# A change to a kernel

A Trainium2 kernel in Tile. Each change is traced through the code before it is run; then its result is given, and at the end why.

## The inputs

From the reference program:

~~~python
D_MODEL = 2048
BATCH = 1
SEQ = 512
DEPTH = 1
CHUNK = 64
D_MIX = D_MODEL
D_REC = D_MIX // 2
REC_BLOCKS = 8
REC_BLOCK_W = D_REC // REC_BLOCKS
CONV_W = 4
LRU_C = 8.0
D_ATT = D_MIX - D_REC
HEAD_DIM = 128
N_HEADS = D_ATT // HEAD_DIM
Q_BLOCK = 128
D_FF = -(-8 * D_MODEL // (3 * 256)) * 256
D_IN = 2 * D_REC + 3 * D_ATT + N_HEADS
EPS = 1e-6
kernel_name = "hymba_rglru_fox_adaln_block"
_drawn_inputs = setup_inputs
def setup_inputs(seed: int = 0) -> dict:
    key = jax.random.key(seed)
    ks = jax.random.split(key, 24)
    f32 = jnp.float32
    nrm = lambda k, shape, s: jax.random.normal(k, shape, f32) * s
    a0 = jax.random.uniform(ks[10], (DEPTH, D_REC), f32, 0.9, 0.999)
    return {
        'x': jax.random.normal(ks[0], (BATCH, SEQ, D_MODEL), f32),
        'c': jax.random.normal(ks[1], (BATCH, D_MODEL), f32),
        'w_ada': nrm(ks[2], (DEPTH, D_MODEL, 6 * D_MODEL), 0.5 * D_MODEL ** -0.5),
        'b_ada': nrm(ks[3], (DEPTH, 6 * D_MODEL), 0.02),
        'g_mix': 1.0 + nrm(ks[4], (DEPTH, D_MODEL), 0.02),
        'w_in': nrm(ks[5], (DEPTH, D_MODEL, D_IN), D_MODEL ** -0.5),
        'conv_w': nrm(ks[6], (DEPTH, CONV_W, D_REC), CONV_W ** -0.5),
        'conv_b': nrm(ks[7], (DEPTH, D_REC), 0.02),
        'w_gate_a': nrm(ks[8], (DEPTH, REC_BLOCKS, REC_BLOCK_W, REC_BLOCK_W), REC_BLOCK_W ** -0.5),
        'b_gate_a': nrm(ks[9], (DEPTH, D_REC), 0.02),
        'w_gate_x': nrm(ks[11], (DEPTH, REC_BLOCKS, REC_BLOCK_W, REC_BLOCK_W), REC_BLOCK_W ** -0.5),
        'b_gate_x': nrm(ks[12], (DEPTH, D_REC), 0.02),
        'lru_logit': jnp.log(a0) - jnp.log1p(-a0),
        'b_forget': 2.0 + nrm(ks[13], (DEPTH, N_HEADS), 0.5),
        'g_q': 1.0 + nrm(ks[14], (DEPTH, HEAD_DIM), 0.02),
        'g_k': 1.0 + nrm(ks[15], (DEPTH, HEAD_DIM), 0.02),
        'g_out_rec': 1.0 + nrm(ks[16], (DEPTH, D_REC), 0.02),
        'g_out_att': 1.0 + nrm(ks[17], (DEPTH, D_ATT), 0.02),
        'w_out': nrm(ks[18], (DEPTH, D_MIX, D_MODEL), D_MIX ** -0.5),
        'g_ffn': 1.0 + nrm(ks[19], (DEPTH, D_MODEL), 0.02),
        'w_up': nrm(ks[20], (DEPTH, D_MODEL, 2 * D_FF), D_MODEL ** -0.5),
        'w_down': nrm(ks[21], (DEPTH, D_FF, D_MODEL), D_FF ** -0.5),
    }
def setup_inputs(seed=0):
    import zlib
    import numpy as np
    out = dict(_drawn_inputs(seed))
    spreads = {}
    factors = {'g_mix': 8.0,
     'conv_b': 5.128,
     'b_gate_a': 25.655,
     'b_gate_x': 24.035,
     'g_q': 8.0,
     'g_k': 8.0,
     'g_out_rec': 25.243,
     'g_out_att': 24.831,
     'g_ffn': 8.0}
    for name, (base, spread) in spreads.items():
        noise = np.random.default_rng([zlib.crc32(name.encode()), seed]).standard_normal(out[name].shape)
        drawn = base * np.exp(spread * noise) if base else spread * noise
        out[name] = __import__('jax').numpy.asarray(drawn.astype(out[name].dtype))
    for name, factor in factors.items():
        out[name] = (out[name] * factor).astype(out[name].dtype)
    return out
~~~

## The kernel

This version passes the check below. Parts that the changes do not touch are left out, as marked.

~~~python
from contextlib import ExitStack
import concourse.bass as bass
import concourse.tile as tile
from concourse import mybir
from concourse.masks import make_identity
from concourse._compat import with_exitstack
F32 = mybir.dt.float32
F32R = mybir.dt.float32r
AF = mybir.ActivationFunctionType
ALU = mybir.AluOpType
AX = mybir.AxisListType
P = 128
D = 2048
S = 512
KT = D // P
NT = S // P
D_REC = 1024
NB = 8
NH = 8
DFF = 5632
FT = DFF // P
EPS = 1e-6
LRU_C = 8.0
GELU_C = 0.044715
GELU_S = 0.7978845608028654
HEAD_DIM = 128
NEG = -1.0e30
SH1, SC1, GT1, SH2, SC2, GT2 = range(6)
V_BADA, V_GMIX, V_GFFN = 0, 96, 112
V_CW, V_CB, V_BA, V_BX, V_LAM, V_GREC, V_GATT, V_GQ, V_GK = 128, 160, 168, 176, 184, 192, 200, 208, 209
NVEC = 210
AHEAD = 2000
RAW = 2
EVAC = 2500
MIX_STEPS = (12, 13, 14, 15)
FORGET_STEP = 4
MIXREC_STEPS = (1, 4)
R1STEP = (7, 9)
T_STEPS = ((10, 11, 13, 15), (0, 4, 9, 15))
YR0_AHEAD = 80
CARRY = (0, 0, 1, 1, 1, 3, 6)
WO_ADA = 5
H_ADA = (3, 4, 7, 10, 14)
HS_STEPS = (6, 7, 8, 9)
ADA_LATE = -300
SPILL_LATE = -900
PARTS = [24, 20]
HS = S // 2
NP = KT // 2
STD = 2
def R(ap):
    return ap.bitcast(F32R)
@with_exitstack
def block_kernel(ctx, tc, xT, crow, adaT, vecs, bfr, w1, wyr, wqkv0, wqkv, wgate, wout, wup0, wups, wdown, outT):
    nc = tc.nc
    PSUM = bass.MemoryType.PSUM
    cp = ctx.enter_context(tc.tile_pool(name="cp", bufs=1))
    wp = ctx.enter_context(tc.tile_pool(name="wp", bufs=3))
    ap_ = ctx.enter_context(tc.tile_pool(name="ap", bufs=2))
    pgp = ctx.enter_context(tc.tile_pool(name="pgp", bufs=1))
    sp = ctx.enter_context(tc.tile_pool(name="sp", bufs=4))
    psa = ctx.enter_context(tc.tile_pool(name="psa", bufs=4, space=PSUM))
    psm = ctx.enter_context(tc.tile_pool(name="psm", bufs=4, space=PSUM))
    drp = ctx.enter_context(tc.tile_pool(name="drp", bufs=1, space=bass.MemoryType.DRAM))
    TAGS = {"h": 32, "b": 16, "c": 16, "d": 4}
    def page(name, tag, shape=None):
        return pgp.tile(shape or [P, S], F32, tag=tag, name=name, bufs=TAGS[tag])
    def acc(name):
        return psa.tile([P, S], F32, tag="acc", name=name)
    def misc(name):
        return psm.tile([P, S], F32, tag="misc", name=name, bufs=3)
    def rgp(name):
        return psm.tile([P, S], F32, tag="rg", name=name, bufs=1)
    def small(w, name, bufs=4):
        return sp.tile([P, w], F32, tag=f"s{w}_{bufs}", name=name, bufs=bufs)
    c_b = cp.tile([P, D], F32, name="c_b")
    vec = cp.tile([P, NVEC], F32, name="vec")
    with tc.high_priority(offset=100000):
        cr = wp.tile([P, 2048], F32, tag="raw", name="cr", bufs=RAW)
        nc.sync.dma_start(out=cr[:1, 1024:2048], in_=crow[:, 1024:2048])
        nc.sync.dma_start(out=c_b[:, :1024], in_=crow[:, :1024].broadcast_to([P, 1024]))
        one = cp.tile([P, P], F32, name="ones")
        nc.vector.memset(one, 1.0)
        nc.scalar.activation(c_b[:, :1024], c_b[:, :1024], AF.Silu)
        for q in (2, 3):
            cs = slice(q * 512, (q + 1) * 512)
            pc = acc(f"cps{q}")
            nc.tensor.matmul(pc, lhsT=one[:1, :], rhs=cr[:1, cs], start=True, stop=True)
            nc.scalar.activation(c_b[:, cs], pc, AF.Silu)
        nc.sync.dma_start(out=vec, in_=vecs)
    ident = cp.tile([P, P], F32, name="ident")
    make_identity(nc, ident)
    ones = one
    mhalf = cp.tile([P, 8], F32, name="mhalf")
    nc.gpsimd.memset(mhalf, -0.5)
    dmask = cp.tile([P, P], F32, name="dmask")
# ... lines 97 to 99 left out
    ident_r = cp.tile([P, P], F32, name="ident_r")
    dmask_r = cp.tile([P, P], F32, name="dmask_r")
    nc.scalar.activation(R(ident_r), ident, AF.Copy)
    nc.scalar.activation(R(dmask_r), dmask, AF.Copy)
    triu = cp.tile([P, P], F32, name="triu")
    nc.gpsimd.affine_select(out=triu, in_=ones, pattern=[[1, P]], compare_op=ALU.is_ge,
                            fill=0.0, base=0, channel_multiplier=-1)
    bfb = cp.tile([P, NH], F32, name="bfb")
    nc.sync.dma_start(out=bfb, in_=bfr.broadcast_to([P, NH]))
    def vcol(base, i=0):
        return vec[:, base + i:base + i + 1]
    ada_acc = [cp.tile([P, 2, KT], F32, name=f"ada_acc{j}") for j in range(6)]
    mods = [cp.tile([P, KT], F32, name=f"mod{j}") for j in range(6)]
    def ada_block(j, i):
        for hf in range(2):
            t = ap_.tile([P, 1024], F32, tag="ada", name=f"ada{j}_{i}_{hf}")
            nc.sync.dma_start(out=t, in_=adaT[j * KT + i, :, hf * 1024:(hf + 1) * 1024])
            cs = c_b[:, hf * 1024:(hf + 1) * 1024]
            ac = ada_acc[j][:, hf, i:i + 1]
            nc.vector.scalar_tensor_tensor(out=t, in0=t, scalar=1.0, in1=cs, op0=ALU.mult, op1=ALU.mult, accum_out=ac)
    def ada_fast(j, i):
        for hf in range(2):
            cs = slice(hf * 1024, (hf + 1) * 1024)
            if hf:
                t = pgp.tile([P, 1024], F32, tag="qk", name=f"adf{j}_{i}", bufs=2)
            else:
                t = ap_.tile([P, 1024], F32, tag="ada", name=f"ada{j}_{i}")
            nc.sync.dma_start(out=t, in_=adaT[j * KT + i, :, cs])
            nc.vector.scalar_tensor_tensor(out=t, in0=t, scalar=1.0, in1=c_b[:, cs],
                                           op0=ALU.mult, op1=ALU.mult, accum_out=ada_acc[j][:, hf, i:i + 1])
    def ada_fin(j):
        nc.vector.tensor_add(mods[j], ada_acc[j][:, 0, :], ada_acc[j][:, 1, :])
        nc.vector.tensor_add(mods[j], mods[j], vec[:, V_BADA + j * KT:V_BADA + (j + 1) * KT])
    pending = []
    tail_lo = []
    def ada_some(n):
        with tc.high_priority(offset=ADA_LATE), tc.issue_after(tail_lo[-1]):
            for _ in range(n):
                if pending:
                    pending.pop(0)()
    def queue_ada(j, fin=None):
        for i in range(KT):
            pending.append(lambda j=j, i=i: ada_block(j, i))
        last = pending.pop()
        def tail():
            last()
            ada_fin(j)
            if fin:
                fin()
        pending.append(tail)
    def split_to(src, name, tag):
        hi, lo = page(name + "h", tag), page(name + "l", tag)
        nc.scalar.activation(R(hi), src, AF.Copy)
        nc.vector.tensor_sub(R(lo), src, hi)
        return hi, lo
    def wsplit(raw_ap, n, name):
        hi = wp.tile([P, 1024], F32, tag="whi", name=name + "h")
        lo = wp.tile([P, 1024], F32, tag="wlo", name=name + "l")
        nc.scalar.activation(R(hi[:, :n]), raw_ap, AF.Copy)
        tail_lo.append(nc.vector.tensor_sub(R(lo[:, :n]), raw_ap, hi[:, :n]).ins)
        return hi, lo
    def mm(ps, l, r, start, stop):
        nc.tensor.matmul(ps, lhsT=R(l), rhs=R(r), start=start, stop=stop)
    def stream(src, kts, width, name, raw_hook=None, ahead=AHEAD):
        for q in range(len(kts) // 4):
            with tc.high_priority(offset=ahead):
                raw = wp.tile([P, 2048], F32, tag="raw", name=f"{name}r{q}", bufs=RAW)
                nc.sync.dma_start(out=raw[:, :4 * width], in_=src[kts[q * 4] // 4])
            if raw_hook:
                raw_hook(q, raw)
            for hf in range(2):
                with tc.high_priority(offset=ahead):
                    hi, lo = wsplit(raw[:, hf * 2 * width:(hf + 1) * 2 * width], 2 * width, f"{name}{q}_{hf}")
                for k2 in range(2):
                    yield kts[q * 4 + hf * 2 + k2], hi[:, k2 * width:(k2 + 1) * width], lo[:, k2 * width:(k2 + 1) * width]
    def fm_group(src, kts, act, name, width=512, ps=None, hooks=None, **kw):
        nf = width // P
        if ps is None:
            ps = [acc(f"{name}p{f}") for f in range(nf)]
        for n, (kt, hi, lo) in enumerate(stream(src, kts, width, name, **kw)):
            ah, al = act[kt]
            for f in range(nf):
                fs = slice(f * P, (f + 1) * P)
                st, en = n == 0, n == len(kts) - 1
                mm(ps[f], hi[:, fs], ah, st, False)
                mm(ps[f], hi[:, fs], al, False, False)
                mm(ps[f], lo[:, fs], ah, False, en)
            for fn in hooks.get(n, ()) if hooks else ():
                fn()
        return ps
    def tm_group(src, act, name, width, hooks=None, **kw):
        ps = [acc(f"{name}p{t}") for t in range(NT)]
        for n, (kt, hi, lo) in enumerate(stream(src, list(range(KT)), width, name, **kw)):
# ... lines 193 to 201 left out
        return ps
    def rms_rstd(ssum, out, n, inv=None):
        nc.gpsimd.tensor_scalar(out=out, in0=ssum, scalar1=1.0 / n, scalar2=EPS, op0=ALU.mult, op1=ALU.add)
        if inv is not None:
            nc.gpsimd.tensor_copy(out=inv, in_=out)
        nc.gpsimd.tensor_tensor(out, out, mhalf[:, :out.shape[-1]], ALU.pow)
        if inv is not None:
            nc.gpsimd.tensor_mul(inv, inv, out)
    def rstd_parts(ssq, n, name, inv=None, times=None, bank=None):
        tok = small(NT, name + "t")
        bank = bank or rgp
        def sums():
            ps = bank(name + "a")
            for t in range(NT):
                nc.tensor.matmul(ps[:, t:t + 1], lhsT=ssq[:, t * P:(t + 1) * P], rhs=ones[:, 0:1], start=True, stop=True)
            nc.vector.tensor_copy(out=tok, in_=ps[:, :NT])
            rms_rstd(tok, tok, n, inv)
            if times is not None:
                nc.gpsimd.tensor_mul(tok, tok, times)
        def spread():
            pb = bank(name + "b")
            for t in range(NT):
                nc.tensor.matmul(pb[:, t * P:(t + 1) * P], lhsT=tok[:, t:t + 1].broadcast_to([P, P]), rhs=ident,
                                 start=True, stop=True)
            out = cp.tile([P, S], F32, name=name, tag="rstd_b", bufs=2)
            nc.scalar.activation(out, pb, AF.Copy)
            return out
        return sums, spread
    def rstd_bcast(*a, **kw):
        sums, spread = rstd_parts(*a, **kw)
        sums()
        return spread()
    def square_acc(ssq, src, first, name, tag):
        if first:
            nc.scalar.activation(ssq, src, AF.Square)
        else:
            sq = page(name, tag)
            nc.scalar.activation(sq, src, AF.Square)
            nc.vector.tensor_add(ssq, ssq, sq)
    def log1p_exp(dst, z, w, name):
        e = small(w, name + "e", 2)
        s = small(w, name + "s", 2)
        q = small(w, name + "q", 2)
        nc.scalar.activation(e, z, AF.Abs)
        nc.scalar.activation(e, e, AF.Exp, scale=-1.0)
        nc.vector.tensor_scalar_add(s, e, 2.0)
        nc.vector.reciprocal(s, s)
        nc.vector.tensor_mul(s, s, e)
        nc.vector.tensor_mul(q, s, s)
        nc.vector.tensor_scalar(out=dst, in0=q, scalar1=2.0 / 15.0, scalar2=2.0 / 13.0, op0=ALU.mult, op1=ALU.add)
        for k in (11, 9, 7, 5, 3, 1):
            nc.vector.tensor_mul(dst, dst, q)
            nc.vector.tensor_scalar_add(dst, dst, 2.0 / k)
        nc.vector.tensor_mul(dst, dst, s)
    ssq_x = cp.tile([P, S], F32, name="ssq_x", tag="ssq", bufs=2)
    bg = cp.tile([P, KT], F32, name="bg")
    nc.vector.tensor_scalar_add(bg, vec[:, V_BADA + SC1 * KT:V_BADA + (SC1 + 1) * KT], 1.0)
    def load_x(kt, name):
        t = ap_.tile([P, S], F32, tag="x", name=f"{name}{kt}", bufs=2)
        nc.sync.dma_start(out=t, in_=xT[kt])
        return t
    A = []
# ... lines 264 to 266 left out
    def w1_loads(kt):
        ada_fast(SC1, kt)
        xt = page(f"x{kt}", "b")
        nc.sync.dma_start(out=xt, in_=xT[kt])
        xs.append(xt)
        raws = [page(f"w1r{kt}_{i}", "d") for i in range(2)]
        for i in range(2):
            nc.sync.dma_start(out=raws[i], in_=w1[kt][:, i * 512:(i + 1) * 512])
        return xt, raws
    for kt in range(KT):
# ... lines 277 to 281 left out
        a = cp.tile([P, 1], F32, name=f"A{kt}")
# ... lines 283 to 287 left out
        nc.scalar.activation(R(h), xt, AF.Copy, scale=a)
        nc.vector.scalar_tensor_tensor(out=R(l), in0=xt, scalar=a, in1=h, op0=ALU.mult, op1=ALU.subtract)
        hp.append((h, l))
        wh = wp.tile([P, 1024], F32, tag="whi", name=f"w1h{kt}")
        wl = wp.tile([P, 1024], F32, tag="wlo", name=f"w1l{kt}")
# ... lines 293 to 302 left out
    xr = [None] * 8
    for f in (4, 5, 6, 7, 0, 1, 2, 3):
# ... lines 305 to 309 left out
        xd = drp.tile([P, S], F32, name=f"xrd{f}")
        with tc.high_priority(offset=SPILL_LATE):
            nc.sync.dma_start(out=xd, in_=t)
        xr[f] = xd
    rstd_x = rstd_bcast(ssq_x, D, "rstd_x", bank=acc)
    hs_ = []
    sh1 = []
    def make_h(kt):
        s1 = cp.tile([P, 1], F32, name=f"sh1_{kt}")
        nc.vector.scalar_tensor_tensor(out=s1, in0=ada_acc[SH1][:, 0, kt:kt + 1], scalar=ada_acc[SH1][:, 1, kt:kt + 1],
                                       in1=vcol(V_BADA + SH1 * KT, kt), op0=ALU.add, op1=ALU.add)
        sh1.append(s1)
        t = xs[kt]
        nc.vector.scalar_tensor_tensor(out=t, in0=t, scalar=A[kt], in1=rstd_x, op0=ALU.mult, op1=ALU.mult)
        h, l = page(f"hh{kt}", "h"), page(f"hl{kt}", "h")
        nc.scalar.activation(R(h), t, AF.Identity, bias=s1)
        nc.vector.scalar_tensor_tensor(out=R(l), in0=t, scalar=s1, in1=h, op0=ALU.add, op1=ALU.subtract)
        hs_.append((h, l))
    def sh1_block(kt):
        ada_fast(SH1, kt)
        make_h(kt)
    hk0 = {}
    for kt in range(10):
        hk0.setdefault(kt * 8 // 5, []).append(lambda kt=kt: sh1_block(kt))
    yr0 = fm_group(wyr[0], list(range(KT)), hp, "yr0", hooks=hk0, ahead=YR0_AHEAD,
                   ps=[misc(f"yr0p{f}") for f in range(3)] + [rgp("yr0p3")])
    yr = []
    for f in range(4):
        t = page(f"yr{f}", "c")
        nc.vector.tensor_mul(t, yr0[f], rstd_x)
        yd = drp.tile([P, S], F32, name=f"yrd{f}")
        with tc.high_priority(offset=SPILL_LATE):
            nc.sync.dma_start(out=yd, in_=t)
        yr.append(yd)
    queue_ada(GT1)
    queue_ada(SC2)
    queue_ada(SH2)
    queue_ada(GT2)
    def add(hooks, n, *fns):
        hooks.setdefault(n, []).extend(fns)
        return hooks
    def ada1():
        ada_some(1)
    cum = cp.tile([P, NT, NH], F32, name="cum")
    cum_d = drp.tile([NT * NH, P], F32, name="cum_d")
    y_att = [None] * NH
    ssq_att = None
    def forget(ps):
        z = cp.tile([P, NT * NH], F32, name="z")
        z3 = z.rearrange("p (t h) -> p t h", t=NT)
        for t in range(NT):
            nc.vector.tensor_add(z3[:, t, :], ps[t][:, 384:392], bfb)
        def rest():
            lf = cp.tile([P, NT * NH], F32, name="lf")
            log1p_exp(lf, z, NT * NH, "lf")
            nc.vector.scalar_tensor_tensor(out=lf, in0=z, scalar=0.0, in1=lf, op0=ALU.min, op1=ALU.subtract)
            pc = rgp("pc")
            nc.tensor.matmul(pc[:, 0:32], lhsT=triu, rhs=lf, start=True, stop=True)
            nc.tensor.matmul(pc[:, 32:64], lhsT=ones, rhs=lf, start=True, stop=True)
            tot = cp.tile([P, 2, 32], F32, name="tot")
            nc.vector.tensor_copy(out=tot.rearrange("p a b -> p (a b)"), in_=pc[:, 0:64])
            cumf = cum.rearrange("p t h -> p (t h)")
            nc.vector.tensor_copy(out=cumf[:, 0:8], in_=tot[:, 0, 0:8])
            run = tot[:, 1, 0:8]
            for t in range(1, NT):
                nc.vector.tensor_add(cumf[:, t * 8:(t + 1) * 8], tot[:, 0, t * 8:(t + 1) * 8], run)
                if t < NT - 1:
                    nc.vector.tensor_add(tot[:, 1, t * 8:(t + 1) * 8], tot[:, 1, t * 8:(t + 1) * 8], run)
                    run = tot[:, 1, t * 8:(t + 1) * 8]
            pt = rgp("pt")
            nc.tensor.transpose(out=pt[:32, :P], in_=cumf, identity=ident)
            ct = cp.tile([P, P], F32, name="ct")
            nc.vector.tensor_copy(out=ct[:32, :], in_=pt[:32, :P])
            nc.sync.dma_start(out=cum_d, in_=ct[:32, :])
        return rest
    cum_v = cum_d.rearrange("(t h) p -> h t p", h=NH)
    gqs = cp.tile([P, 1], F32, name="gqs")
    nc.vector.tensor_scalar_mul(gqs, vcol(V_GQ), HEAD_DIM ** -0.5)
    def head_evac(h, ps):
        qk = pgp.tile([P, NT, 2 * P], F32, tag="qk", name=f"qk{h}", bufs=2)
        v = page(f"v{h}", "d", [P, NT, P])
        for t in range(NT):
            if t % 2:
                nc.vector.tensor_copy(out=qk[:, t, :], in_=ps[t][:, 0:256])
            else:
                nc.scalar.activation(qk[:, t, :], ps[t][:, 0:256], AF.Copy)
            nc.scalar.activation(v[:, t, :], ps[t][:, 256:384], AF.Copy)
        return qk[:, :, 0:P], qk[:, :, P:2 * P], v
    def attention(h, q, k, v):
        st = {}
        def stats():
            ss = small(8, f"ss{h}")
            for a, z in ((0, q), (1, k)):
                sq = page(f"sq{h}_{a}", "b", [P, NT, P])
                nc.scalar.activation(sq, z, AF.Square)
                nc.vector.tensor_reduce(out=ss[:, 4 * a:4 * a + 4], in_=sq, axis=AX.X, op=ALU.add)
            rms_rstd(ss, ss, HEAD_DIM)
            for a, z in ((0, q), (1, k)):
                nc.vector.tensor_tensor(z, z, ss[:, 4 * a:4 * a + 4].unsqueeze(2).broadcast_to([P, NT, P]), ALU.mult)
        def qk_t():
            qkT = []
            for a, z, g in ((0, q, gqs), (1, k, vcol(V_GK))):
                pt = misc(f"qkt{h}_{a}")
                for t in range(NT):
                    nc.tensor.transpose(out=pt[:, t * P:(t + 1) * P], in_=z[:, t, :], identity=ident)
                zt = page(f"qkT{h}_{a}", "b")
                nc.scalar.activation(zt, pt, AF.Copy, scale=g)
                qkT.append(zt)
            st["qk"] = qkT
            cb = ap_.tile([P, NT, P], F32, tag="cb", name=f"cb{h}", bufs=1)
            nc.sync.dma_start(out=cb, in_=cum_v[h:h + 1].broadcast_to([P, NT, P]))
            cbf = cb.rearrange("p t d -> p (t d)")
            st["p"] = []
            for b in range(NT):
                n = (b + 1) * P
                bt = page(f"bt{h}_{b}", "b")
                nc.scalar.activation(bt[:, :n], cbf[:, :n], AF.Identity, scale=-1.0, bias=cum[:, b, h:h + 1])
                st["p"].append(bt)
        def score(b):
            qT, kT = st["qk"]
            n = (b + 1) * P
            bs = slice(b * P, n)
            ps = misc(f"s{h}_{b}")
            nc.tensor.matmul(ps[:, :n], lhsT=qT[:, bs], rhs=kT[:, :n], start=True, stop=False)
            mm(ps[:, bs], ident_r, dmask_r, False, True)
            p = st["p"][b]
            nm, sm = small(1, f"nm{h}_{b}"), small(1, f"sm{h}_{b}")
            nc.vector.tensor_tensor_reduce(out=p[:, :n], in0=ps[:, :n], in1=p[:, :n], scale=-1.0, scalar=3.0e38,
                                           op0=ALU.add, op1=ALU.min, accum_out=nm)
            nc.scalar.activation(p[:, :n], p[:, :n], AF.Exp, scale=-1.0, bias=nm, accum_out=sm)
            nc.vector.reciprocal(sm, sm)
            nc.vector.tensor_scalar_mul(p[:, :n], p[:, :n], sm)
        def pt_(kb):
            pt = misc(f"pt{h}_{kb}")
            ks = slice(kb * P, (kb + 1) * P)
            for b in range(kb, NT):
                nc.tensor.transpose(out=pt[:, b * P:(b + 1) * P], in_=st["p"][b][:, ks], identity=ident)
            qs = slice(kb * P, S)
            pT = page(f"pT{h}_{kb}", "b")
            nc.scalar.activation(pT[:, qs], pt[:, qs], AF.Copy)
            st[kb] = pT
        def pv(kb):
            if kb == 0:
                st["po"] = misc(f"po{h}")
            po = st["po"]
            qs = slice(kb * P, S)
            nc.tensor.matmul(po[:, qs], lhsT=v[:, kb, :], rhs=st[kb][:, qs], start=kb == 0, stop=kb == NT - 1)
            if kb == NT - 1:
                if h == NH - 1:
                    y = pgp.tile([P, 1024], F32, tag="qk", name=f"ya{h}", bufs=2)[:, :S]
                else:
                    y = page(f"ya{h}", "b")
                nc.scalar.activation(y, po, AF.Copy)
                square_acc(ssq_att, y, h == 0, f"sqa{h}", "b")
                if h == NH - 1:
                    y_att[h] = y
                else:
                    y_att[h] = drp.tile([P, S], F32, name=f"yad{h}")
                    nc.sync.dma_start(out=y_att[h], in_=y)
        L = lambda f, *a: (lambda: f(*a))
        return [L(stats), L(qk_t), L(score, 0), L(score, 1), L(score, 2), L(score, 3),
                L(pt_, 0), L(pt_, 1), L(pv, 0), L(pt_, 2), L(pv, 1), L(pt_, 3), L(pv, 2), L(pv, 3)]
    spn = cp.tile([P, NB], F32, name="spn")
    zl = cp.tile([P, NB], F32, name="zl")
    hs = [None] * NB
    def gelu2(y, name, tag):
        w = page(name, tag)
        nc.scalar.activation(w, y, AF.Square)
        nc.vector.scalar_tensor_tensor(out=w, in0=w, scalar=1.0 / GELU_C, in1=y, op0=ALU.add, op1=ALU.mult)
        nc.scalar.activation(w, w, AF.Tanh, scale=GELU_C * GELU_S)
        nc.vector.scalar_tensor_tensor(out=w, in0=w, scalar=1.0, in1=y, op0=ALU.add, op1=ALU.mult)
        return w
    nc.vector.tensor_scalar_mul(zl, vec[:, V_LAM:V_LAM + NB], -1.0)
    def make_spn():
        log1p_exp(spn, zl, NB, "spn")
        nc.vector.scalar_tensor_tensor(out=spn, in0=zl, scalar=0.0, in1=spn, op0=ALU.max, op1=ALU.add)
        nc.vector.tensor_scalar_mul(spn, spn, -LRU_C)
    bin_ = cp.tile([P, 12], F32, name="bin")
    ba = []
    def bias_in(kt):
        if kt == 0:
            ba.extend(page(f"ba{j}", "c") for j in range(3))
        for j, sd in enumerate((w1[kt][:, :512], w1[kt][:, 512:],
                                wyr[0][kt // 4][:, (kt % 4) * 512:(kt % 4 + 1) * 512])):
            src = ap_.tile([P, S], F32, tag="x", name=f"bw{kt}_{j}", bufs=2)
            nc.sync.dma_start(out=src, in_=sd)
            s1 = sh1[kt]
            if kt == 0:
                nc.vector.tensor_scalar_mul(ba[j], src, s1)
            else:
                nc.vector.scalar_tensor_tensor(out=ba[j], in0=src, scalar=s1, in1=ba[j], op0=ALU.mult, op1=ALU.add)
    def bias_sum():
        ps = rgp("binp")
        for f in range(12):
            nc.tensor.matmul(ps[:, f:f + 1], lhsT=ba[f // 4][:, (f % 4) * P:(f % 4 + 1) * P], rhs=ones[:, 0:1],
                             start=True, stop=True)
        nc.vector.tensor_copy(out=bin_, in_=ps[:, :12])
    def rec_pair(ns):
        X, U, GP, RG, IG, last = {}, {}, {}, {}, {}, {}
        PG = []
        def conv(n):
            x = page(f"xrl{n}", "c")
            nc.sync.dma_start(out=x, in_=xr[n])
            X[n] = x
            nc.vector.tensor_mul(x, x, rstd_x)
            nc.scalar.activation(x, x, AF.Identity, bias=bin_[:, n:n + 1])
            u = page(f"u{n}", "c")
            nc.scalar.activation(u, x, AF.Identity, scale=vcol(V_CW, n * 4 + 3), bias=vcol(V_CB, n))
            for j in (1, 2, 3):
                nc.vector.scalar_tensor_tensor(out=u[:, j:], in0=x[:, :S - j], scalar=vcol(V_CW, n * 4 + 3 - j),
                                               in1=u[:, j:], op0=ALU.mult, op1=ALU.add)
            U[n] = u
            gw = page(f"gw{n}", "c", [P, 256])
            nc.sync.dma_start(out=gw, in_=wgate[n])
            GP[n] = gw
        def gate(n, a):
            ps = rgp(f"gp{n}_{a}") if len(PG) == 3 else misc(f"gp{n}_{a}")
            cs = slice(a * P, (a + 1) * P)
            nc.tensor.matmul(ps, lhsT=GP[n][:, cs], rhs=U[n], start=True, stop=True)
            PG.append(ps)
        def gates():
            for n in ns:
                for a in range(2):
                    g = page(f"g{n}_{a}", "c")
                    last["sig"] = nc.scalar.activation(g, PG.pop(0), AF.Sigmoid, bias=vcol(V_BA + a * NB, n))
                    (RG, IG)[a][n] = g
            with tc.issue_after(last["sig"].ins):
                for n in ns:
                    nc.scalar.activation(X[n], RG[n], AF.Tanh, scale=spn[:, n:n + 1])
                for n in ns:
                    last["exp"] = nc.scalar.activation(RG[n], RG[n], AF.Exp, scale=spn[:, n:n + 1])
            for n in ns:
                nc.vector.tensor_mul(IG[n], IG[n], U[n])
            for n in ns:
                nc.vector.tensor_mul(U[n], RG[n], RG[n])
                nc.vector.scalar_tensor_tensor(out=X[n], in0=U[n], scalar=1.0, in1=X[n], op0=ALU.add, op1=ALU.mult)
        def scan():
            with tc.issue_after(last["exp"].ins):
                for n in ns:
                    nc.scalar.activation(X[n], X[n], AF.Sqrt, scale=-1.0)
            for n in ns:
                nc.vector.tensor_mul(IG[n], IG[n], X[n])
            for n in ns:
                nc.vector.tensor_tensor_scan(out=U[n], data0=RG[n], data1=IG[n], initial=0.0, op0=ALU.mult, op1=ALU.add)
                hs[n] = U[n]
        def finish():
            for n in ns:
                if n < 4:
                    yl = page(f"yrl{n}", "c")
                    nc.sync.dma_start(out=yl, in_=yr[n])
                    nc.scalar.activation(yl, yl, AF.Identity, bias=bin_[:, 8 + n:9 + n])
                    rec_out(n, gelu2(yl, f"ge{n}", "c"))
                else:
                    hs[n] = drp.tile([P, S], F32, name=f"hsd{n}")
                    nc.sync.dma_start(out=hs[n], in_=U[n])
        L = lambda f, *a: (lambda: f(*a))
        n0, n1 = ns
        return [L(conv, n0), L(conv, n1), L(gate, n0, 0), L(gate, n0, 1), L(gate, n1, 0), L(gate, n1, 1), L(gates), L(scan), L(finish)]
    ssq_att = cp.tile([P, S], F32, name="ssq_att", tag="ssq", bufs=2)
    ssq_rec = cp.tile([P, S], F32, name="ssq_rec", tag="ssq", bufs=2)
    def rec_out(n, g):
        y = hs[n]
        nc.vector.scalar_tensor_tensor(out=y, in0=g, scalar=0.5, in1=y, op0=ALU.mult, op1=ALU.mult)
        square_acc(ssq_rec, y, n == 0, f"sqr{n}", "c")
        if n < 4:
            hs[n] = drp.tile([P, S], F32, name=f"yrecd{n}")
            nc.sync.dma_start(out=hs[n], in_=y)
        else:
            hs[n] = y
    ATT_STEPS = (None, 6, 8, 8, 9, 9, 12, 12, 13, 13, 14, 14, 15, 15)
    LAST_STEPS = (None, 3, 5, 5, 6, 6, 9, 9, 10, 10, 13, 13, 13, 13)
    REC_STEPS = (4, 8)
    carry = []
    hk0 = {}
    for i in range(6):
        add(hk0, i * 2, lambda i=i: sh1_block(10 + i))
    ps = tm_group(wqkv0, hs_, "h0", 392, hooks=hk0)
    frest = None
    for h in range(NH):
        with tc.high_priority(offset=EVAC):
            ev = head_evac(h, ps)
        if h == 0:
            frest = forget(ps)
            make_spn()
        att = attention(h, *ev)
        att[0]()
        hk = {}
        for n, f in zip(CARRY, carry):
            add(hk, n, f)
        carry = []
        if h == 0:
            add(hk, FORGET_STEP, frest)
        for n, f in zip((ATT_STEPS if h < NH - 1 else LAST_STEPS)[1:], att[1:]):
            add(hk, n, f)
        if h < 2:
            for kt in range(8):
                add(hk, kt * 2, lambda kt=kt + 8 * h: bias_in(kt))
        if h == 2:
            add(hk, 1, bias_sum)
        if 2 <= h < 6:
            rp = rec_pair((2 * h - 4, 2 * h - 3))
            for n, f in zip(REC_STEPS, rp):
                add(hk, n, f)
            carry = rp[len(REC_STEPS):]
        if h >= 2:
            for n in H_ADA:
                add(hk, n, ada1)
        if h < NH - 1:
            ps = tm_group(wqkv[h], hs_, f"h{h + 1}", 384, hooks=hk)
    add(hk, 8, ada1)
    att_rms = cp.tile([P, NT], F32, name="att_rms")
    mix = [None] * KT
    def reload(src, name):
        t = ap_.tile([P, S], F32, tag="x", name=name, bufs=2)
        nc.sync.dma_start(out=t, in_=src)
        return t
    def mix_att(i):
        y = reload(y_att[i], f"yal{i}") if i < NH - 1 else y_att[i]
        h, l = page(f"mx{8 + i}h", "b"), page(f"mx{8 + i}l", "b")
        g = vcol(V_GATT, i)
        nc.scalar.activation(R(h), y, AF.Copy, scale=g)
        nc.vector.scalar_tensor_tensor(out=R(l), in0=y, scalar=g, in1=h, op0=ALU.mult, op1=ALU.subtract)
        mix[8 + i] = (h, l)
    def load_hs(n):
        t = page(f"hsl{n}", "c")
        nc.sync.dma_start(out=t, in_=hs[n])
        hs[n] = t
    for i in range(4):
        add(hk, HS_STEPS[i], lambda i=i: load_hs(4 + i))
        add(hk, MIX_STEPS[i], lambda i=i: mix_att(i))
    yr1 = fm_group(wyr[1], list(range(KT)), hs_, "yr1", hooks=hk)
    for i in range(4, NH):
        mix_att(i)
    gy = []
    for f in range(4):
# ... lines 645 to 647 left out
        nc.vector.scalar_tensor_tensor(out=w, in0=w, scalar=1.0 / GELU_C, in1=g, op0=ALU.add, op1=ALU.mult)
        nc.scalar.activation(w, w, AF.Tanh, scale=GELU_C * GELU_S)
        nc.vector.scalar_tensor_tensor(out=w, in0=w, scalar=1.0, in1=g, op0=ALU.add, op1=ALU.mult)
        gy.append(w)
    for f in range(4):
        rec_out(4 + f, gy[f])
# ... lines 654 to 656 left out
    def mix_sums():
        att_sums()
        rec_sums()
    def mix_rec():
        st_att.append(att_spread())
        ratio = rec_spread()
        for i in range(NB):
            y = reload(hs[i], f"hsr{i}") if i < 4 else hs[i]
            nc.vector.scalar_tensor_tensor(out=y, in0=y, scalar=vcol(V_GREC, i), in1=ratio, op0=ALU.mult, op1=ALU.mult)
            mix[i] = split_to(y, f"mx{i}", "h")
    def bank(i, f, name):
        return acc(name) if i % 2 == 0 else (misc(name) if f < 3 else rgp(name))
    korder = list(range(8, 16)) + list(range(8))
    a2 = cp.tile([P, KT], F32, name="a2")
    hr = []
    a2_done = []
    def with_a2():
        if not a2_done:
            while len(pending) > KT:
                ada_some(1)
            nc.vector.scalar_tensor_tensor(out=a2, in0=mods[SC2], scalar=1.0, in1=vec[:, V_GFFN:V_GFFN + KT], op0=ALU.add, op1=ALU.mult)
            a2_done.append(1)
    def make_hr(kt):
        h, l = page(f"hrh{kt}", "h"), page(f"hrl{kt}", "h")
        s = a2[:, kt:kt + 1]
        nc.scalar.activation(R(h), x1[kt], AF.Copy, scale=s)
        nc.vector.scalar_tensor_tensor(out=R(l), in0=x1[kt], scalar=s, in1=h, op0=ALU.mult, op1=ALU.subtract)
        hr.append((h, l))
    ssq_1 = cp.tile([P, S], F32, name="ssq_1", tag="ssq", bufs=2)
    x1 = [None] * KT
    late = []
    def x1_fin(t, kt):
        xt = load_x(kt, "x3_")
        nc.vector.scalar_tensor_tensor(out=t, in0=t, scalar=mods[GT1][:, kt:kt + 1], in1=xt, op0=ALU.mult, op1=ALU.add)
        square_acc(ssq_1, t, kt == 0, f"sq1_{kt}", "d")
    for g in range(4):
        hk = {}
        for n in range(WO_ADA):
            add(hk, 16 * n // WO_ADA, ada1)
        if g == 0:
            add(hk, MIXREC_STEPS[0], mix_sums)
            add(hk, MIXREC_STEPS[1], mix_rec)
        for n, fn in zip((5, 7, 9, 11), late):
            add(hk, n, fn)
        late = []
        ps = fm_group(wout[g], korder, mix, f"wo{g}", hooks=hk, ps=[bank(g, f, f"wo{g}p{f}") for f in range(4)])
        for f in range(4):
            kt = g * 4 + f
            t = page(f"x1_{kt}", "c")
            gt = mods[GT1][:, kt:kt + 1]
            if g < 3:
                nc.vector.tensor_mul(t, ps[f], st_att[0])
            else:
                xt = load_x(kt, "x3_")
                nc.vector.scalar_tensor_tensor(out=t, in0=ps[f], scalar=gt, in1=st_att[0], op0=ALU.mult, op1=ALU.mult)
                nc.vector.tensor_add(t, t, xt)
            x1[kt] = t
            if g < 3:
                late.append(lambda t=t, kt=kt: x1_fin(t, kt))
            else:
                square_acc(ssq_1, t, kt == 0, f"sq1_{kt}", "d")
# ... lines 718 to 726 left out
    T = {p: [None] * NP for p in range(1, 8)}
    b11 = []
    t_tags = ["b"] * 14 + ["h"] * 28 + ["h"] * 4 + ["b"] * 2 + ["c"] * 8
    def make_h2(kt):
        t = ap_.tile([P, S], F32, tag="x", name=f"h2x{kt}", bufs=2)
        nc.vector.scalar_tensor_tensor(out=t, in0=x1[kt], scalar=a2[:, kt:kt + 1], in1=r1[0], op0=ALU.mult, op1=ALU.mult)
        nc.scalar.activation(t, t, AF.Identity, bias=mods[SH2][:, kt:kt + 1])
        x1d[kt] = drp.tile([P, S], F32, name=f"x1d{kt}")
        nc.sync.dma_start(out=x1d[kt], in_=x1[kt])
        return t
    def t_split(src, name):
        hi, lo = page(name + "h", t_tags.pop(0)), page(name + "l", t_tags.pop(0))
        nc.scalar.activation(R(hi), src, AF.Copy)
        nc.vector.tensor_sub(R(lo), src, hi)
        return hi, lo
# ... lines 742 to 755 left out
        for (pa, pb), src, nm in (((2, 3), t2, "tc"), ((5, 6), ta, "td"), ((7, 4), tb, "te")):
# ... lines 757 to 759 left out
    def up_bias(q, raw, acc_):
        for k in range(4):
            kt = q * 4 + k
            src = raw[:, k * 512:(k + 1) * 512]
            s2 = mods[SH2][:, kt:kt + 1]
            if kt == 0:
                nc.vector.tensor_scalar_mul(acc_, src, s2)
            else:
                nc.vector.scalar_tensor_tensor(out=acc_, in0=src, scalar=s2, in1=acc_, op0=ALU.mult, op1=ALU.add)
    actd = []
    def spill_act(src, f):
        hi, lo = page(f"ach{f}", "c"), page(f"acl{f}", "c")
        nc.scalar.activation(R(hi), src, AF.Copy)
        nc.vector.tensor_sub(R(lo), src, hi)
        d = drp.tile([2, P, S], F32, name=f"actd{f}")
        nc.sync.dma_start(out=d[0], in_=hi)
        nc.sync.dma_start(out=d[1], in_=lo)
        actd.append(d)
    def up_out(gi, ps, bup, fs):
        for f in fs:
            t, t2 = page(f"sg{gi}_{f}", "d"), page(f"su{gi}_{f}", "d")
            nc.vector.tensor_mul(t, ps[f], r1[0])
            nc.scalar.activation(t, t, AF.Silu, bias=bup[:, f:f + 1])
            nc.vector.tensor_mul(t2, ps[2 + f], r1[0])
            nc.vector.scalar_tensor_tensor(out=t, in0=t2, scalar=bup[:, 2 + f:3 + f], in1=t, op0=ALU.add, op1=ALU.mult)
            spill_act(t, 2 * gi + f)
    def up_fin(gi, ps, bu_acc):
        bup = cp.tile([P, 4], F32, name=f"bup{gi}")
        pb = acc(f"bup_p{gi}") if gi % 2 else misc(f"bup_p{gi}")
        for f in range(4):
            nc.tensor.matmul(pb[:, f:f + 1], lhsT=bu_acc[:, f * P:(f + 1) * P], rhs=ones[:, 0:1], start=True, stop=True)
        with tc.high_priority(offset=600):
            nc.vector.tensor_copy(out=bup, in_=pb[:, :4])
        return lambda: up_out(gi, ps, bup, range(2))
    for gi in range(STD):
        hk = {}
# ... lines 796 to 801 left out
        bu_acc = cp.tile([P, S], F32, name=f"bu_acc{gi}", tag="rstd_b", bufs=2)
        ps = fm_group(wup0[gi], list(range(KT)), hr, f"up{gi}", hooks=hk, raw_hook=lambda q, raw: up_bias(q, raw, bu_acc),
                      ps=[bank(gi, f, f"up{gi}p{f}") for f in range(4)])
# ... lines 805 to 807 left out
    def fast_chunk(f, c):
        nm = f"uq{f}_{c}"
        with tc.high_priority(offset=AHEAD):
            if c:
                ra = pgp.tile([P, 1024], F32, tag="qk", name=nm + "ra", bufs=2)
                rb = ap_.tile([P, 1024], F32, tag="ada", name=nm + "rb")
            else:
                raw = wp.tile([P, 2048], F32, tag="raw", name=nm + "r", bufs=RAW)
# ... lines 816 to 838 left out
    for f in range(2 * STD, FT):
        ps = [bank(f, b, f"uf{f}p{b}") for b in range(4)]
# ... lines 841 to 853 left out
        w1_, w2_ = (ap_.tile([P, S], F32, tag="x", name=f"uw{f}_{i}", bufs=2) for i in range(2))
# ... lines 855 to 868 left out
    for pi, part in enumerate(PARTS):
# ... lines 870 to 875 left out
        last = pi == len(PARTS) - 1
        for g in range(4):
# ... lines 878 to 894 left out
            for f in range(4):
# ... lines 896 to 902 left out
                if not last:
                    t = page(f"dnt{kt}", "d")
                    nc.scalar.activation(t, ps[f], AF.Copy)
                    dn_a[kt] = drp.tile([P, S], F32, name=f"dna{kt}")
# ... lines 907 to 917 left out
def _pieces(w):
    import numpy as np
    k, n = w.shape
    return np.ascontiguousarray(w.reshape(k // 512, 4, 128, n).transpose(0, 2, 1, 3)).reshape(k // 512, 128, 4 * n)
def _quads(w):
    import numpy as np
    q = w.reshape(2, 4, 2, 128, 2, 44, 128)[..., 2 * STD:, :].transpose(5, 0, 3, 4, 2, 1, 6)
    g = [q[:, :, :, 0, 0], q[:, :, :, 0, 1], q[:, :, :, 1, 1], q[:, :, :, 1, 0]]
    return np.ascontiguousarray(np.stack(g, axis=3)).reshape(44 - 2 * STD, 2, 128, 2048)
def kernel(**inputs):
# ... lines 928 to 958 left out
    for name, a in arrays.items():
        a = np.ascontiguousarray(a)
        ins["in_" + name] = a
        args.append(nc.dram_tensor("in_" + name, a.shape, mybir.dt.from_np(a.dtype), kind="ExternalInput").ap())
    args.append(nc.dram_tensor("out_T", (16, 128, 512), F32, kind="ExternalOutput").ap())
# ... lines 964 to 969 left out
~~~

## The check

Each version is built for the chip and then run in the instruction-level simulator with its race detector on. The run must end, and the outputs must be finite and agree with the reference within bounds. A version can fail by a data race, a semaphore race, a deadlock, NaN or inf, wrong values, a read of memory that it has not written, or a refusal by the build. The simulator fills memory that was never written with NaN and refuses most reads of bytes that still belong to an earlier tile. Tile gives a tile its slot at its first write; tiles of one tag take their slots in the order in which the code first writes them, while other ready work may be reordered; a deadlock over slots is found when the kernel is built. The race detector takes semaphore waits and drains, with what follows from them, as order. Queue order serves between TensorE's matmuls and transposes, except in the row-tile case below; on another engine it does not order a compute instruction's write after an earlier compute instruction's read, whatever the distance. It also counts as data races, when nothing orders them, two engines on one PSUM bank and 32-partition quadrant, reads included; two matmuls from different row tiles of one tiling mode into one bank and quadrant; and two Pool instructions in which different Q7 cores both read or both write the same 16 partitions, the cores being counted from each operand's start partition. A wait on an engine's compute instruction covers its earlier compute instructions. Most reads of SBUF or PSUM bytes last written under another tensor's name are refused, padding included.

## Change 1, to the kernel above

~~~diff
--- before.py
+++ after.py
@@ -38,7 +38,7 @@
 R1STEP = (7, 9)
 T_STEPS = ((10, 11, 13, 15), (0, 4, 9, 15))
 YR0_AHEAD = 80
-CARRY = (0, 0, 1, 1, 1, 3, 6)
+CARRY = (4, 4, 5, 5, 5, 7, 7, 10)
 WO_ADA = 5
 H_ADA = (3, 4, 7, 10, 14)
 HS_STEPS = (6, 7, 8, 9)
@@ -110,10 +110,18 @@
         return vec[:, base + i:base + i + 1]
     ada_acc = [cp.tile([P, 2, KT], F32, name=f"ada_acc{j}") for j in range(6)]
     mods = [cp.tile([P, KT], F32, name=f"mod{j}") for j in range(6)]
+    ada_ready = {}
+    def ada_load(j, i):
+        ts = [ap_.tile([P, 1024], F32, tag="ada", name=f"ada{j}_{i}_{hf}") for hf in range(2)]
+        for hf in range(2):
+            nc.sync.dma_start(out=ts[hf], in_=adaT[j * KT + i, :, hf * 1024:(hf + 1) * 1024])
+        ada_ready[j, i] = ts
     def ada_block(j, i):
+        if (j, i) not in ada_ready:
+            ada_load(j, i)
+        ts = ada_ready.pop((j, i))
         for hf in range(2):
-            t = ap_.tile([P, 1024], F32, tag="ada", name=f"ada{j}_{i}_{hf}")
-            nc.sync.dma_start(out=t, in_=adaT[j * KT + i, :, hf * 1024:(hf + 1) * 1024])
+            t = ts[hf]
             cs = c_b[:, hf * 1024:(hf + 1) * 1024]
             ac = ada_acc[j][:, hf, i:i + 1]
             nc.vector.scalar_tensor_tensor(out=t, in0=t, scalar=1.0, in1=cs, op0=ALU.mult, op1=ALU.mult, accum_out=ac)
@@ -132,21 +140,23 @@
         nc.vector.tensor_add(mods[j], mods[j], vec[:, V_BADA + j * KT:V_BADA + (j + 1) * KT])
     pending = []
     tail_lo = []
-    def ada_some(n):
+    def ada_some(n, ahead=True):
         with tc.high_priority(offset=ADA_LATE), tc.issue_after(tail_lo[-1]):
             for _ in range(n):
                 if pending:
-                    pending.pop(0)()
+                    pending.pop(0)[1]()
+                    if ahead and pending and pending[0][0][0] != GT2:
+                        ada_load(*pending[0][0])
     def queue_ada(j, fin=None):
         for i in range(KT):
-            pending.append(lambda j=j, i=i: ada_block(j, i))
-        last = pending.pop()
+            pending.append(((j, i), lambda j=j, i=i: ada_block(j, i)))
+        at, last = pending.pop()
         def tail():
             last()
             ada_fin(j)
             if fin:
                 fin()
-        pending.append(tail)
+        pending.append((at, tail))
     def split_to(src, name, tag):
         hi, lo = page(name + "h", tag), page(name + "l", tag)
         nc.scalar.activation(R(hi), src, AF.Copy)
@@ -357,8 +367,10 @@
     def forget(ps):
         z = cp.tile([P, NT * NH], F32, name="z")
         z3 = z.rearrange("p (t h) -> p t h", t=NT)
-        for t in range(NT):
-            nc.vector.tensor_add(z3[:, t, :], ps[t][:, 384:392], bfb)
+        with tc.high_priority(offset=EVAC):
+            for t in range(NT):
+                nc.vector.tensor_add(z3[:, t, :], ps[t][:, 384:392], bfb)
+        tot = cp.tile([P, 2, 32], F32, name="tot")
         def rest():
             lf = cp.tile([P, NT * NH], F32, name="lf")
             log1p_exp(lf, z, NT * NH, "lf")
@@ -366,7 +378,6 @@
             pc = rgp("pc")
             nc.tensor.matmul(pc[:, 0:32], lhsT=triu, rhs=lf, start=True, stop=True)
             nc.tensor.matmul(pc[:, 32:64], lhsT=ones, rhs=lf, start=True, stop=True)
-            tot = cp.tile([P, 2, 32], F32, name="tot")
             nc.vector.tensor_copy(out=tot.rearrange("p a b -> p (a b)"), in_=pc[:, 0:64])
             cumf = cum.rearrange("p t h -> p (t h)")
             nc.vector.tensor_copy(out=cumf[:, 0:8], in_=tot[:, 0, 0:8])
@@ -376,12 +387,14 @@
                 if t < NT - 1:
                     nc.vector.tensor_add(tot[:, 1, t * 8:(t + 1) * 8], tot[:, 1, t * 8:(t + 1) * 8], run)
                     run = tot[:, 1, t * 8:(t + 1) * 8]
+        def rest2():
+            cumf = cum.rearrange("p t h -> p (t h)")
             pt = rgp("pt")
             nc.tensor.transpose(out=pt[:32, :P], in_=cumf, identity=ident)
             ct = cp.tile([P, P], F32, name="ct")
             nc.vector.tensor_copy(out=ct[:32, :], in_=pt[:32, :P])
             nc.sync.dma_start(out=cum_d, in_=ct[:32, :])
-        return rest
+        return rest, rest2
     cum_v = cum_d.rearrange("(t h) p -> h t p", h=NH)
     gqs = cp.tile([P, 1], F32, name="gqs")
     nc.vector.tensor_scalar_mul(gqs, vcol(V_GQ), HEAD_DIM ** -0.5)
@@ -413,7 +426,8 @@
                 for t in range(NT):
                     nc.tensor.transpose(out=pt[:, t * P:(t + 1) * P], in_=z[:, t, :], identity=ident)
                 zt = page(f"qkT{h}_{a}", "b")
-                nc.scalar.activation(zt, pt, AF.Copy, scale=g)
+                with tc.high_priority(offset=EVAC):
+                    nc.scalar.activation(zt, pt, AF.Copy, scale=g)
                 qkT.append(zt)
             st["qk"] = qkT
             cb = ap_.tile([P, NT, P], F32, tag="cb", name=f"cb{h}", bufs=1)
@@ -434,11 +448,12 @@
             mm(ps[:, bs], ident_r, dmask_r, False, True)
             p = st["p"][b]
             nm, sm = small(1, f"nm{h}_{b}"), small(1, f"sm{h}_{b}")
-            nc.vector.tensor_tensor_reduce(out=p[:, :n], in0=ps[:, :n], in1=p[:, :n], scale=-1.0, scalar=3.0e38,
-                                           op0=ALU.add, op1=ALU.min, accum_out=nm)
-            nc.scalar.activation(p[:, :n], p[:, :n], AF.Exp, scale=-1.0, bias=nm, accum_out=sm)
-            nc.vector.reciprocal(sm, sm)
-            nc.vector.tensor_scalar_mul(p[:, :n], p[:, :n], sm)
+            with tc.high_priority(offset=EVAC):
+                nc.vector.tensor_tensor_reduce(out=p[:, :n], in0=ps[:, :n], in1=p[:, :n], scale=-1.0, scalar=3.0e38,
+                                               op0=ALU.add, op1=ALU.min, accum_out=nm)
+                nc.scalar.activation(p[:, :n], p[:, :n], AF.Exp, scale=-1.0, bias=nm, accum_out=sm)
+                nc.vector.reciprocal(sm, sm)
+                nc.vector.tensor_scalar_mul(p[:, :n], p[:, :n], sm)
         def pt_(kb):
             pt = misc(f"pt{h}_{kb}")
             ks = slice(kb * P, (kb + 1) * P)
@@ -446,7 +461,8 @@
                 nc.tensor.transpose(out=pt[:, b * P:(b + 1) * P], in_=st["p"][b][:, ks], identity=ident)
             qs = slice(kb * P, S)
             pT = page(f"pT{h}_{kb}", "b")
-            nc.scalar.activation(pT[:, qs], pt[:, qs], AF.Copy)
+            with tc.high_priority(offset=EVAC):
+                nc.scalar.activation(pT[:, qs], pt[:, qs], AF.Copy)
             st[kb] = pT
         def pv(kb):
             if kb == 0:
@@ -486,18 +502,25 @@
         nc.vector.tensor_scalar_mul(spn, spn, -LRU_C)
     bin_ = cp.tile([P, 12], F32, name="bin")
     ba = []
+    bias_src = {}
+    def bias_load(n):
+        kt, j = divmod(n, 3)
+        if kt < KT:
+            sd = (w1[kt][:, :512], w1[kt][:, 512:], wyr[0][kt // 4][:, (kt % 4) * 512:(kt % 4 + 1) * 512])[j]
+            bias_src[n] = ap_.tile([P, S], F32, tag="x", name=f"bw{kt}_{j}", bufs=2)
+            nc.sync.dma_start(out=bias_src[n], in_=sd)
     def bias_in(kt):
         if kt == 0:
             ba.extend(page(f"ba{j}", "c") for j in range(3))
-        for j, sd in enumerate((w1[kt][:, :512], w1[kt][:, 512:],
-                                wyr[0][kt // 4][:, (kt % 4) * 512:(kt % 4 + 1) * 512])):
-            src = ap_.tile([P, S], F32, tag="x", name=f"bw{kt}_{j}", bufs=2)
-            nc.sync.dma_start(out=src, in_=sd)
-            s1 = sh1[kt]
+            bias_load(0)
+            bias_load(1)
+        for j in range(3):
+            src, s1 = bias_src.pop(3 * kt + j), sh1[kt]
             if kt == 0:
                 nc.vector.tensor_scalar_mul(ba[j], src, s1)
             else:
                 nc.vector.scalar_tensor_tensor(out=ba[j], in0=src, scalar=s1, in1=ba[j], op0=ALU.mult, op1=ALU.add)
+            bias_load(3 * kt + j + 2)
     def bias_sum():
         ps = rgp("binp")
         for f in range(12):
@@ -507,10 +530,13 @@
     def rec_pair(ns):
         X, U, GP, RG, IG, last = {}, {}, {}, {}, {}, {}
         PG = []
+        def fetch(n):
+            X[n] = page(f"xrl{n}", "c")
+            nc.sync.dma_start(out=X[n], in_=xr[n])
+            GP[n] = page(f"gw{n}", "c", [P, 256])
+            nc.sync.dma_start(out=GP[n], in_=wgate[n])
         def conv(n):
-            x = page(f"xrl{n}", "c")
-            nc.sync.dma_start(out=x, in_=xr[n])
-            X[n] = x
+            x = X[n]
             nc.vector.tensor_mul(x, x, rstd_x)
             nc.scalar.activation(x, x, AF.Identity, bias=bin_[:, n:n + 1])
             u = page(f"u{n}", "c")
@@ -519,9 +545,6 @@
                 nc.vector.scalar_tensor_tensor(out=u[:, j:], in0=x[:, :S - j], scalar=vcol(V_CW, n * 4 + 3 - j),
                                                in1=u[:, j:], op0=ALU.mult, op1=ALU.add)
             U[n] = u
-            gw = page(f"gw{n}", "c", [P, 256])
-            nc.sync.dma_start(out=gw, in_=wgate[n])
-            GP[n] = gw
         def gate(n, a):
             ps = rgp(f"gp{n}_{a}") if len(PG) == 3 else misc(f"gp{n}_{a}")
             cs = slice(a * P, (a + 1) * P)
@@ -552,11 +575,16 @@
             for n in ns:
                 nc.vector.tensor_tensor_scan(out=U[n], data0=RG[n], data1=IG[n], initial=0.0, op0=ALU.mult, op1=ALU.add)
                 hs[n] = U[n]
+        YL = {}
+        def fetch_y():
+            for n in ns:
+                if n < 4:
+                    YL[n] = page(f"yrl{n}", "c")
+                    nc.sync.dma_start(out=YL[n], in_=yr[n])
         def finish():
             for n in ns:
                 if n < 4:
-                    yl = page(f"yrl{n}", "c")
-                    nc.sync.dma_start(out=yl, in_=yr[n])
+                    yl = YL[n]
                     nc.scalar.activation(yl, yl, AF.Identity, bias=bin_[:, 8 + n:9 + n])
                     rec_out(n, gelu2(yl, f"ge{n}", "c"))
                 else:
@@ -564,7 +592,7 @@
                     nc.sync.dma_start(out=hs[n], in_=U[n])
         L = lambda f, *a: (lambda: f(*a))
         n0, n1 = ns
-        return [L(conv, n0), L(conv, n1), L(gate, n0, 0), L(gate, n0, 1), L(gate, n1, 0), L(gate, n1, 1), L(gates), L(scan), L(finish)]
+        return [L(fetch, n0), L(fetch, n1), L(conv, n0), L(conv, n1), L(gate, n0, 0), L(gate, n0, 1), L(gate, n1, 0), L(gate, n1, 1), L(gates), L(scan), L(fetch_y), L(finish)]
     ssq_att = cp.tile([P, S], F32, name="ssq_att", tag="ssq", bufs=2)
     ssq_rec = cp.tile([P, S], F32, name="ssq_rec", tag="ssq", bufs=2)
     def rec_out(n, g):
@@ -576,9 +604,11 @@
             nc.sync.dma_start(out=hs[n], in_=y)
         else:
             hs[n] = y
-    ATT_STEPS = (None, 6, 8, 8, 9, 9, 12, 12, 13, 13, 14, 14, 15, 15)
-    LAST_STEPS = (None, 3, 5, 5, 6, 6, 9, 9, 10, 10, 13, 13, 13, 13)
-    REC_STEPS = (4, 8)
+    ATT_STEPS = (None, 6, 8, 9, 10, 11, 14, 14, 15)
+    TAIL_STEPS = (0, 0, 1, 1, 2)
+    LAST_STEPS = (None, 4, 5, 6, 7, 8, 10, 10, 11, 11, 12, 12, 13, 14)
+    tail = []
+    REC_STEPS = (0, 3, 5, 9)
     carry = []
     hk0 = {}
     for i in range(6):
@@ -594,13 +624,18 @@
         att = attention(h, *ev)
         att[0]()
         hk = {}
+        for n, f in zip(TAIL_STEPS, tail):
+            add(hk, n, f)
         for n, f in zip(CARRY, carry):
             add(hk, n, f)
         carry = []
         if h == 0:
-            add(hk, FORGET_STEP, frest)
-        for n, f in zip((ATT_STEPS if h < NH - 1 else LAST_STEPS)[1:], att[1:]):
+            add(hk, FORGET_STEP, frest[0])
+            add(hk, FORGET_STEP + 2, frest[1])
+        steps = ATT_STEPS if h < NH - 1 else LAST_STEPS
+        for n, f in zip(steps[1:], att[1:]):
             add(hk, n, f)
+        tail = att[len(steps):]
         if h < 2:
             for kt in range(8):
                 add(hk, kt * 2, lambda kt=kt + 8 * h: bias_in(kt))
@@ -673,7 +708,7 @@
     def with_a2():
         if not a2_done:
             while len(pending) > KT:
-                ada_some(1)
+                ada_some(1, False)
             nc.vector.scalar_tensor_tensor(out=a2, in0=mods[SC2], scalar=1.0, in1=vec[:, V_GFFN:V_GFFN + KT], op0=ALU.add, op1=ALU.mult)
             a2_done.append(1)
     def make_hr(kt):
~~~

### Trace

1. Hunks in order.
- `CARRY`: 8 steps.
- `ada_load`/`ada_block`: both halves are loaded together, tag `ada` (pool `ap_`, 2 slots).
- `ada_some`/`queue_ada`: `pending` holds `((j,i), fn)`; the next block is prefetched unless it is GT2.
- `forget`: z adds at EVAC priority, `tot` declared earlier, `rest2` split off (`rg` bank, `ct`, `cum_d`).
- `qk_t`, `score`, `pt_`: priority only.
- `bias_load`/`bias_in`: loads run two ahead, tag `x` (2 slots).
- `rec_pair`: `fetch` and `fetch_y` split off, tag `c` (16 slots), 12 steps.
- Step tables and head loop: five attention steps move into the next group (`misc` 3 banks, tags `b`, `d`, `qk`).
- `with_a2`: no prefetch.

2. Do the tables drop a step? `att` has 14 entries and `ATT_STEPS` 9. `att[1:9]` is qk_t 6, score 8, 9, 10, 11, pt0 14, pt1 14, pv0 15. `tail = att[9:]` is pt2, pv1, pt3, pv2, pv3, matching the 5 entries (0,0,1,1,2). For h=7, `LAST_STEPS` has 14 entries, so `att[14:]` is empty; the tail of head 6 goes into the `hk` given to `yr1`. There each pt(kb) precedes pv(kb): 10/11, 10/12, 11/13, 12/14. `rp` has 12 entries: 4 by `REC_STEPS`, 8 by `CARRY`. Pairs start at h=2..5 and are carried at h=3..6. Nothing is lost. The hook call in `tm_group` is left out; in `fm_group` hooks run after each step n.

3. Is `cum_d` written before `cb` reads it? At h=0 `rest2` and `qk_t` both sit at step 6. `add(hk, FORGET_STEP + 2, frest[1])` comes before the loop over `steps`, so `dma_start(out=cum_d, ...)` is traced before `dma_start(out=cb, in_=cum_v...)`. `cum_d` is a pool tile, so Tile puts the wait between them. `cum` is complete at step 4. On `rg`, `pc` is released by the copy into `tot` at step 4, before `pt` at step 6. `tot` is first written by that copy, all 64 columns.

4. Can three `misc` banks run out while `po` stays open across the group boundary? Step 14: pt0, pt1, each freed by its `pT` copy. Step 15: `po`. Step 0: pt2. Step 1: pt3. Step 2: pv3, then `activation(y, po, AF.Copy)` frees `po`. At most `po` and two pt tiles are live, and each pt needs only a `b` page to leave. Carried gates take three `misc` at steps 4, 4, 5 and `rgp` when `len(PG) == 3`; `gates` at step 5 drains all four before `qkt` at 6. At h=7 qk_t is at step 4, after the tail of head 6, and `carry` is empty. No cycle forms.

5. Does the open group in `po` survive? The Trainium skill, "PSUM — Partial Sum Buffer", states that a first matmul clears written-bits only in the bank of its own output. `po` is a full bank [128, 512] and stays live from pv0 (`start=kb == 0`, columns 0:512) to pv3. The intervening matmuls and transposes write `acc` tiles or other `misc` tiles, which are other banks. The sums of pv1 (128:512), pv2 (256:512) and pv3 (384:512) accumulate as intended.

6. Tags `d`, `qk`, `b` with two heads overlapping. `v{h}` lives to step 2 of the next group beside `v{h+1}`: 2 of 4. `qk{h}` dies at qk_t, before `qk{h+1}`; `ya7` is written at step 14 after `qk7` died at step 4. On `b` at the boundary: bt2, bt3, pT1, two `sq`, then pT2, pT3, `ya`, `sqa`: nine at most of 16. In `yr1`, `mix_att(0..3)` adds two pages each at steps 12 to 15, while head 7 holds at most bt3, pT1..pT3 and `sqa7`. `y_att[6]` is set at step 2 of `yr1`, before `mix_att(6)` after the group. `ssq_att` is still first written by head 0 (`h == 0`), ahead of head 1's add.

7. Tag `c`, worst group h=3 or 4. Start: old X, GP, U = 6. Fetch at step 0 gives 8, at step 3 gives 10. Step 5: four `g` pages give 14 if the old GP are not yet freed, `u` of the new conv 15; the GP go with the gate matmuls, leaving 13. Step 7: `scan` frees X, RG, IG (6), leaving 7; `fetch_y` gives 9. Step 9: 10. Step 10: `ge`, `sqr` give 12. At h=2: three `ba` plus 2 at step 0. The peak is under 16. `conv` at step 5 reads `X[n0]` fetched at 0 and `bin_` written by `bias_sum` at step 1; `conv` at 9 reads the fetch of step 3. `YL` is filled at 7 and read at 10. `hs[6]`, `hs[7]` reach DRAM at h=6 step 10, before `load_hs`.

8. Tag `x`, two slots held ahead. kt=0: loads 0, 1; read 0, load 2; read 1, load 3; read 2, load 4. kt=7 (h=0, step 14) ends holding 24, 25, which kt=8 reads at h=1 step 0. kt=15: read 45, load 47; read 46 and 47, with loads 48 and 49 skipped by `if kt < KT`. Each load follows the read that frees its slot. The source index `divmod(n, 3)` gives the old (kt, j). Does another `x` tile need a slot meanwhile? `reload`, `load_x`, `make_h2` and the `uw{f}_{i}` tiles come from `yr1` on, when none is held.

9. Tag `ada`: a prefetch holds both slots until the next `ada_block`. Could another user starve? `ada_fast` ends in group h0, before the first `ada1` at h=2. The other user is `rb` in `fast_chunk`. Count of `ada1`: 6 heads × 5 = 30, plus 1 at step 8 = 31; four `wo` groups × 5 = 51. Entries 1 to 48 are GT1, SC2, SH2. Call 1 loads for itself and prefetches entry 2; call 47 prefetches entry 48; call 48 (g=3, second) sees `pending[0][0][0] == GT2` and loads nothing. Calls 49 to 51 load and consume at once. `ada_ready` is therefore empty before the up phase. The call site of `with_a2` is left out; in its loop the first pop consumes any prefetched pair and `ahead=False` adds none. `tail` entries keep their key through `at`, so (j,15) is found. The prefetch DMA follows the two reads that free the slots, and the `issue_after` edge binds only the VectorE instructions to a `tail_lo` that needs no `ada` slot.

10. Raised priorities. The z adds read `ps[t][:, 384:392]` on VectorE while ScalarE reads the same bank in `head_evac`. The PSUM page warns that two engines reading one bank and quadrant collide. Both reads are of the one tile `ps[t]`, and Tile serializes same-bank pairs of two engines within a tensor, at any priority. In `score`, each of the four instructions depends on the data of the one before (`nm`, `p`, `sm`). No operand, engine or shape changes, no pool gains a tag or a slot, and the code has no explicit semaphore.

11. Weighing. Every moved read has its writer traced earlier under the same name, and every tag has room on the traced order. The riskiest new access is the held pair of `ada` slots against `rb` in `fast_chunk`, closed by `pending[0][0][0] != GT2` with the count of 51 calls; next is `cb` against `cum_d`, closed by the order of the `add` calls. The residual risk is a slot deadlock at build from lines left out. The version is expected to pass.

Verdict before the run: it passes the check (chance of passing: 85 in 100).

### Result

The version passed the check. It also gave the right result on a Trainium2 chip.

## Why change 1 passed

A near version deadlocked:

~~~text
DeadlockException: Deadlock detected!
Tile uq6_1ra_8096 (needed by I-8099, InstDMACopy from kernel.py::853) is waiting for a slot of tag 'qk' of pool 'pgp' (bufs=2); all of that tag's slots are held by uq4_1ra_7616, uq5_1ra_7856.
Tile uq4_1rb_7617 (needed by I-7618, InstDMACopy from kernel.py::852) is waiting for a slot of tag 'ada' of pool 'ap' (bufs=2); all of that tag's slots are held by ada5_3_0_6528, ada5_3_1_6529.
[cut]
~~~

From that version to this one:

~~~diff
--- before.py
+++ after.py
@@ -146,5 +146,5 @@
                 if pending:
                     pending.pop(0)[1]()
-                    if ahead and pending:
+                    if ahead and pending and pending[0][0][0] != GT2:
                         ada_load(*pending[0][0])
     def queue_ada(j, fin=None):
~~~

The weak place is the prefetch in `ada_some`: `ada_load` writes two tiles of tag `ada`, pool `ap` has two slots for it, so a prefetched block holds the whole tag until its `ada_block` reads it. The deciding rule comes from the code and the message: a pair that holds both slots of a tag deadlocks the build if its reader depends on, or is held by an order such as an `issue_after` edge behind, work that needs a slot of that tag, here `rb` in `fast_chunk`; a reader that is merely traced later may be reordered.

The printed hooks call `ada1` 30 + 1 + 20 = 51 times; GT1, SC2 and SH2 fill entries 1 to 48. With `pending[0][0][0] != GT2`, call 48 prefetches nothing, and calls 49 to 51 load and read at once, so `ada_ready` is empty before the up phase.

Without that test, call 51 runs block (5, 2) and prefetches (5, 3). The message names exactly those holders, `ada5_3_0_6528` and `ada5_3_1_6529`, and the waiter `uq4_1rb_7617`, from the first `f` (`2 * STD` = 4). The wait of `uq6_1ra_8096` on `qk` likely follows: `uq4_1ra_7616` stays held while its chunk lacks `rb`. The reader of (5, 3) is in left-out lines and the message is cut; it likely comes behind work that needs `rb`. The original `ada_block` was safe because each load was traced directly before its read. The near version's deadlock is found at build, so no program reaches a chip.

The trace in hindsight. Step 9 decided it: it counted 51 calls, placed call 48 second in g=3, and named `rb` as the user that the GT2 test protects. Step 5 is wrong in one detail: the matmuls that come between pv0 and pv3 do not all write `acc` or `misc` tiles, since `bias_sum` at step 1 of h=2 writes `rgp("binp")` while `po` of head 1 is open. That tile is also another bank, so the step's conclusion holds. The holders `ada5_3_0_6528` and `ada5_3_1_6529` agree with that count. Three steps rested on left-out lines: step 2 on the hook call in `tm_group`, step 8 on there being no unprinted user of tag `x`, step 9 on the call site of `with_a2` and the body of `fast_chunk`. The pass settles the doubt in step 11 about a slot deadlock from those lines. Whether `ahead=False` in `with_a2` is needed is not shown by these two runs."}

To carry over. When a change adds a prefetch that holds every slot of a tag, count the calls to find which tile is still held after the last call of a phase, and check that its reader is traced before the next other user of that tag.
